# A change to a kernel

A Trainium2 kernel in raw Bass. Each change is traced through the code before it is run; then its result is given, and at the end why.

## The inputs

From the reference program:

~~~python
D_MODEL = 1024
BATCH = 1
SEQ = 256
DEPTH = 2
GRID_W = 64
CTX_LEN = 256
MLA_HEADS = 8
QK_NOPE = 64
QK_ROPE = 32
V_HEAD = 64
Q_LORA = 384
KV_LORA = 256
CONV_CH = 256
CONV_WIDTH = 31
SC_CH = 256
SC_WIDTH = 3
N_BRANCH = 3
D_FF = int(math.ceil(8 * D_MODEL / 3 / 256)) * 256
N_MOD = 6
ROPE_THETA = 10000.0
EPS = 1e-6
Q_BLOCK = 128
Q_A_END = Q_LORA
KV_A_END = Q_A_END + KV_LORA + QK_ROPE
GLU_END = KV_A_END + 2 * CONV_CH
SC_END = GLU_END + 3 * SC_CH
GATE_END = SC_END + N_BRANCH * D_MODEL
IN_COLS = GATE_END
kernel_name = 'hybrid_mla_conformer_shortconv_dit'
_drawn_inputs = setup_inputs
def setup_inputs(seed: int = 0) -> dict:
    key = jax.random.key(seed)
    ks = iter(jax.random.split(key, 32))
    def nrm(shape, scale):
        return jax.random.normal(next(ks), shape, jnp.float32) * scale
    def gain(shape):
        return 1.0 + nrm(shape, 0.02)
    return {
        'x': nrm((BATCH, SEQ, D_MODEL), 1.0),
        'c': nrm((BATCH, D_MODEL), 1.0),
        'ctx': nrm((BATCH, CTX_LEN, D_MODEL), 1.0),
        'c_ctx': nrm((D_MODEL,), 1.0),
        'w_mod': nrm((DEPTH, D_MODEL, N_MOD * D_MODEL), 0.5 * D_MODEL ** -0.5),
        'b_mod': nrm((DEPTH, N_MOD * D_MODEL), 0.01),
        'ln1_g': gain((DEPTH, D_MODEL)),
        'w_in': nrm((DEPTH, D_MODEL, IN_COLS), D_MODEL ** -0.5),
        'q_a_norm_g': gain((DEPTH, Q_LORA)),
        'w_q_b': nrm((DEPTH, Q_LORA, MLA_HEADS * (QK_NOPE + QK_ROPE)), Q_LORA ** -0.5),
        'kv_a_norm_g': gain((DEPTH, KV_LORA)),
        'w_kv_b': nrm((DEPTH, KV_LORA, MLA_HEADS * (QK_NOPE + V_HEAD)), KV_LORA ** -0.5),
        'w_mla_o': nrm((DEPTH, MLA_HEADS * V_HEAD, D_MODEL), (MLA_HEADS * V_HEAD) ** -0.5),
        'conv_dw': nrm((DEPTH, CONV_WIDTH, CONV_CH), CONV_WIDTH ** -0.5),
        'conv_dw_b': nrm((DEPTH, CONV_CH), 0.01),
        'conv_ln_g': gain((DEPTH, CONV_CH)),
        'conv_ln_b': nrm((DEPTH, CONV_CH), 0.01),
        'w_conv_o': nrm((DEPTH, CONV_CH, D_MODEL), CONV_CH ** -0.5),
        'sc_dw': nrm((DEPTH, SC_WIDTH, SC_CH), SC_WIDTH ** -0.5),
        'w_sc_o': nrm((DEPTH, SC_CH, D_MODEL), SC_CH ** -0.5),
        'w_o': nrm((DEPTH, D_MODEL, D_MODEL), D_MODEL ** -0.5),
        'ln2_g': gain((DEPTH, D_MODEL)),
        'w_ff1': nrm((DEPTH, D_MODEL, D_FF), D_MODEL ** -0.5),
        'w_ff3': nrm((DEPTH, D_MODEL, D_FF), D_MODEL ** -0.5),
        'w_ff2': nrm((DEPTH, D_FF, D_MODEL), D_FF ** -0.5),
        'final_g': gain((D_MODEL,)),
    }
def setup_inputs(seed=0):
    import zlib
    import numpy as np
    out = dict(_drawn_inputs(seed))
    spreads = {}
    factors = {'ctx': 4.631,
     'b_mod': 3.288,
     'ln1_g': 5.147,
     'q_a_norm_g': 27.337,
     'w_q_b': 2.718,
     'kv_a_norm_g': 26.359,
     'conv_dw_b': 64.0,
     'conv_ln_g': 200.0,
     'conv_ln_b': 200.0,
     'ln2_g': 21.222,
     'final_g': 23.082}
    for name, (base, spread) in spreads.items():
        noise = np.random.default_rng([zlib.crc32(name.encode()), seed]).standard_normal(out[name].shape)
        drawn = base * np.exp(spread * noise) if base else spread * noise
        out[name] = __import__('jax').numpy.asarray(drawn.astype(out[name].dtype))
    for name, factor in factors.items():
        out[name] = (out[name] * factor).astype(out[name].dtype)
    return out
~~~

## The kernel

This version passes the check below. Parts that the changes do not touch are left out, as marked.

~~~python
import math
from contextlib import ExitStack, contextmanager
import concourse.bass as bass
from concourse import mybir
D = 1024
SEQ = 256
DEPTH = 2
HEADS, NOPE, ROPE, VH = 8, 64, 32, 64
QL, KVL = 384, 256
CH = 256
TAPS, SC_TAPS = 31, 3
FF = 2816
GRID_W = 64
EPS = 1e-6
P = 128
DT = D // P
T = 2 * SEQ
# ... lines 18 to 22 left out
SCALE = (NOPE + ROPE) ** -0.5
# ... lines 24 to 28 left out
TURN = 16
STEPS = 8
STEP_AFTER = (5, 8, 11, 14)
BRANCH_FOLDS = [10, 11, 18, 19, 22, 23, 26, 27]
FF_VECTORS = [(0, 5, 2), (1, 0, 2), (1, 1, 2), (1, 2, 1), (1, 3, 1), (1, 4, 1), (1, 5, 1)]
# ... lines 34 to 42 left out
PART = DT // PARTS
LN1, LN2, QG, KVG, CB, LNG, LNB, CDW, SCW = 0, 8, 16, 19, 21, 23, 25, 27, 27 + 2 * TAPS
# ... lines 45 to 55 left out
AHEAD = 3
# ... lines 57 to 78 left out
    before = [(t, t.n, k) for t, k in steps]
    with eng.Fori(0, times) as i:
        for t, _, k in before:
# ... lines 82 to 88 left out
        self.bank, self.done, self.before, self.drained = bank, done, before, drained
class Place:
    def __init__(self):
        self.chunk, self.tiles, self.operand, self.unit, self.duo, self.square, self.added, self.heads, self.gates, self.mod = (Tally() for _ in range(10))
        self.turn = self.layers = self.fours = 0
# ... lines 94 to 99 left out
    def tile(self):
        b = self.ring % 4
        self.ring += 1
        before = self.uses[b].now()
        return Tile(b, self.tiles.next(), before, self.uses[b].next())
    @contextmanager
    def loop(self, eng, times, chunks=0, tiles=0, operands=0, units=0, duos=0, squares=0, heads=0, gates=0, mods=0, extra=()):
        self.ring = 0
        steps = [(self.chunk, chunks), (self.tiles, tiles), (self.operand, operands),
                 (self.unit, units), (self.duo, duos), (self.square, squares), (self.heads, heads), (self.gates, gates), (self.mod, mods), *extra]
        steps += [(u, (tiles - b + 3) // 4 if tiles > b else 0) for b, u in enumerate(self.uses)]
# ... lines 111 to 114 left out
def build(nc, x, c, ctx_in, c_ctx, w_mod, b_mod, ln1_g, w_in, q_a_norm_g, w_q_b, kv_a_norm_g,
# ... lines 116 to 120 left out
    with stack:
        def sb(name, shape, dt=F32):
            return stack.enter_context(nc.sbuf_tensor(name, shape, dt))
        def sem(name):
            return stack.enter_context(nc.semaphore(name))
        X = sb("X", [P, DT, T])
        Wraw = sb("Wraw", [P, SLOTS, SLOT])
        Whi = sb("Whi", [P, SLOTS, SLOT], F32R)
        Wlo = sb("Wlo", [P, SLOTS, SLOT], F32R)
        Hhi = sb("Hhi", [P, DT, T], F32R)
        Hlo = sb("Hlo", [P, DT, T], F32R)
        G = sb("G", [P, DT, T])
        Uhi = sb("Uhi", [P, 9, T], F32R)
        Ulo = sb("Ulo", [P, 9, T], F32R)
        QT, CT0, AT0, CO0, SO0 = 0, 3, 5, 0, 2
        ATT = sb("ATT", [P, 7 * T])
# ... lines 137 to 140 left out
        PR = sb("PR", [P, 2, T])
# ... lines 142 to 144 left out
        U = sb("U", [P, 2, 2, SEQ + 2 * PAD])
        ACC = sb("ACC", [P, 2, T])
        C = sb("C", [P, 2, 2, SEQ + 2])
        BG = sb("BG", [P, 2, T])
        V = sb("V", [P, 4, HEADS * VH])
        SQ, TG = V[:, 0:2, :], V[:, 2:4, :]
        SUM = sb("SUM", [P, T])
        ROOT = sb("ROOT", [P, T])
        RT = sb("RT", [P, 4])
        LINES = sb("LINES", [P, 2, D])
        GATE_ROW, GAIN_ROW = LINES[:, 0, :], LINES[:, 1, :]
        RSTD = sb("RSTD", [P, T])
        Z = sb("Z", [P, 2, T])
        TAB = sb("TAB", [P, 2, T])
        COS, SIN = TAB[:, 0, :], TAB[:, 1, :]
# ... lines 160 to 165 stand in the diff
        AV = sb("AV", [P, DT, 2])
        CTH = sb("CTH", [P, 16])
        CS = sb("CS", [P, 2, DT])
        CV = sb("CV", [P, DT, 32])
        WARM = sb("WARM", [P, 8])
        NM = sb("NM", [P, 2])
        RS = sb("RS", [P, 2])
        RR = sb("RR", [P, 2])
# ... lines 174 to 196 left out
        S = [stack.enter_context(nc.psum_tensor(f"scores{b}", [P, T], F32)) for b in range(2)]
        PT = stack.enter_context(nc.psum_tensor("probsT", [P, T], F32))
        PV = stack.enter_context(nc.psum_tensor("attended", [P, T], F32))
        BY_TOKEN = [(S[0], S[1]), (PT, PV)]
        XT = G[:, 0:4, :]
        def channel_block(i, j):
            return 2 * (i % 2) + j
        def down_order():
            return [(0, (18, 19)), (1, (18, 19)), (2, (18, 19)), (0, (20, 21)), (1, (20, 21)), (2, (20, 21)), (3, (18, 19, 20, 21))]
        x_in = [sem("x_in"), sem("ctx_in")]
        x_squared = sem("x_squared")
# ... lines 208 to 213 stand in the diff
        padded = sem("padded")
        raw_in = [sem(f"raw_in{b}") for b in range(SLOTS)]
        values_in = sem("values_in")
        fours_in = sem("fours_in")
        slot_free = sem("slot_free")
        hi_done = sem("hi_done")
        lo_done = [sem(f"lo_done{b}") for b in range(SLOTS)]
# ... lines 221 to 228 left out
        selector = sem("selector")
        mod_rows = sem("mod_rows")
        mod_cols = sem("mod_cols")
        mod_done = sem("mod_done")
        tile_done = sem("tile_done")
        drained = [sem(f"drained{b}") for b in range(4)]
        sq_done = sem("sq_done")
        sq_summed = sem("sq_summed")
        root_done = sem("root_done")
# ... lines 238 to 251 left out
        pool_step = sem("pool_step")
# ... lines 253 to 272 left out
        def parts(kind, slot):
# ... lines 274 to 280 left out
            if kind == "rope":
                both = Whi[:, slot, 0:DT * 2 * ROPE].rearrange("p (g e n) -> p g e n", g=DT, e=2)
                src = Wraw[:, slot, 0:DT * ROPE].rearrange("p (g n) -> p g n", g=DT)
                return [(src, both[:, :, 0, :], both[:, :, 1, :])]
# ... lines 285 to 293 left out
        def split_hi(act, at, kind):
# ... lines 295 to 305 left out
            if at.tiles.n:
                act.wait_ge(tile_done, at.tiles.now())
            for raw, hi, _ in parts(kind, slot):
# ... lines 309 to 311 left out
        def split_lo(eng, mine, at, kind):
            slot = at.chunk.n % SLOTS
            if slot % 2 == mine if at.split_by_slot else mine:
                eng.wait_ge(hi_done, at.chunk.now() + 1)
                for raw, hi, lo in parts(kind, slot):
                    last = eng.tensor_tensor(lo, raw, hi.bitcast(F32), ALU.subtract)
                last.then_inc(lo_done[slot], 1)
# ... lines 319 to 324 stand in the diff
            return Z[:, i // 2 % 2, half[i % 2]]
        def by_stream(ap, l):
            return ap.rearrange("p (s n) -> p s n", s=2)[:, 0:NS[l], :]
        def duos_of(l):
            return [(s * SEQ + q * P, 2 * s, 4 - 2 * s) for s in range(NS[l]) for q in range(2)]
        def stat_root(l, k):
            return k + 1 + (1 if l == 0 and k == 4 else 2 if l else 0) + 5 * l
        @block.sync
        def _(sp):
            at = Place()
            def load(w, row0, k, col, width):
# ... lines 336 to 341 left out
                sp.dma_start(Wraw[:, slot, 0:k * width].rearrange("p (k n) -> p k n", k=k),
                             w[row0:row0 + k * P, bass.ds(col, width)].rearrange(
# ... lines 344 to 384 left out
            for l in range(DEPTH):
# ... lines 386 to 471 left out
                def loaded():
# ... lines 473 to 476 left out
                    for n in range(len(FF_FOLDS)):
                        if sent == (3 if n < MSLOTS else min(FF_FOLDS[n - MSLOTS] + 7, LAST_FF)):
                            of, v, _ = FF_VECTORS[n // STEPS]
# ... lines 480 to 496 left out
            for b, h, src, ready, n in ((0, 0, 0, out_scaled, 1), (0, 1, 1, out_scaled, 2),
                                        (1, 0, 4, out_ready, 1), (1, 1, 3, out_scaled, 3)):
                sp.wait_ge(ready, n)
                sp.dma_start(out[0, b * P:(b + 1) * P, h * T:(h + 1) * T], X[:, src, :]).then_inc(stored, 16)
            sp.wait_ge(stored, 64)
        @block.gpsimd
        def _(pool):
            at = Place()
            step = Tally()
            def mark(ins):
                ins.then_inc(pool_step, 1)
                return step.next()
            v = mark(pool.memset(IDN[:, :], 0.0))
            pool.memset(CV[:, :, :], 0.0).then_inc(consts, 1)
            pool.memset(ONES[:, :], 1.0).then_inc(consts, 1)
            mark(pool.memset(ROWSEL[:, :], 0.0))
            pool.wait_ge(pool_step, v)
            pool.affine_select(out=IDN[:, :], in_=IDN[:, :], compare_op=ALU.not_equal, fill=1.0,
# ... lines 515 to 520 stand in the diff
                v = mark(pool.memset(SUM[:, :], 0.0))
                pool.wait_ge(pool_step, v)
            def add_square(n):
                slot = at.square.n % 2
                if at.added.n:
                    pool.wait_ge(sq_summed, at.added.n)
                pool.wait_ge(sq_done, at.square.n + 1)
                pool.tensor_tensor(SUM[:, 0:n], SUM[:, 0:n], SQ[:, slot, 0:n], ALU.add).then_inc(sq_summed, 1)
                at.square.next()
                at.added.next()
            def add_halves():
                for s in range(2):
                    look()
                    slot = at.square.n % 2
                    pool.wait_ge(sq_summed, at.added.n)
                    pool.wait_ge(sq_done, at.square.n + 1)
                    pool.tensor_tensor(SUM[:, half[s]], SUM[:, half[s]], SQ[:, slot, half[s]],
                                       ALU.add).then_inc(sq_summed, 1)
                    at.square.n += 2
                    at.added.next()
            def look(kind="plain"):
                split_lo(pool, 0, at, kind)
            for _ in range(AHEAD):
# ... lines 544 to 548 left out
            for l in range(DEPTH):
                TQ = NS[l] * SEQ
                nxt = ahead(projection_kinds(l), HEAD_KINDS)
                def step_in():
                    look(next(nxt))
                clear_sum(stat_root(l, 0))
                if l == 0:
                    next(nxt)
                for _ in range(5 if l else 4):
                    step_in()
                at.square.n += 2
                for _ in range(2):
                    add_square(TQ)
                    step_in()
                at.square.next()
                for _ in range(9):
                    step_in()
# ... lines 566 to 580 left out
                clear_sum(stat_root(l, 2))
# ... lines 582 to 586 left out
                else:
                    look()
                    at.square.next()
                for g, n in enumerate(FF_GROUPS if l == 0 else []):
                    last = g == len(FF_GROUPS) - 1
                    with at.loop(pool, n // 2, chunks=4):
                        for _ in range(4):
                            look()
                    if last:
                        clear_sum(stat_root(l, 4))
# ... lines 597 to 600 left out
                    else:
                        with at.loop(pool, 2, chunks=4):
                            for _ in range(4):
                                look()
        @block.scalar
        def _(act):
# ... lines 607 to 609 left out
            def copy_out(dst, n=T, func=ACT.Copy, scale=1.0, m=P):
                t = at.tile()
                act.wait_ge(tile_done, t.done)
                act.activation(dst, banks[t.bank][0:m, 0:n], func, scale=scale).then_inc(drained[t.bank], 1)
                return t
            def square(src, n, i, count):
                slot = at.square.n % 2
                if i >= 2:
                    act.wait_ge(sq_summed, at.added.n + i - 1)
                if i == count - 1 and count > 2:
                    at.added.n += count - 1
                act.activation(SQ[:, slot, 0:n], src, ACT.Square).then_inc(sq_done, 1)
                at.square.next()
            def root(n, width):
                t = at.tile()
# ... lines 625 to 630 stand in the diff
                act.activation(WARM[:, w:w + 1], ONES[:, 0:1], ACT.Sqrt)
            def mod_row(part=None):
                n = P if part is not None else T if at.turn == PARTS else T // 2
                if at.turn == PARTS:
                    act.wait_ge(mod_used, TURN)
                elif part is None:
                    act.wait_ge(summed, at.turn - PARTS)
                else:
                    act.wait_ge(first_used, part + 1)
                if at.turn:
                    act.wait_ge(mod_cols, at.turn)
                act.activation(ROW[:, 0:n], S[0][:, 0:n], ACT.Copy).then_inc(mod_rows, 1)
                at.turn += 1
            def operand(dst, src, z=True, scale=1.0):
# ... lines 645 to 647 left out
                act.activation(dst, src, ACT.Copy, scale=scale).then_inc(op_hi, 1)
                at.operand.next()
            def normed_h(l, mod, n_streams, blocks=range(DT)):
                for k in blocks:
                    for s in range(n_streams):
                        at.z += 1
                        act.wait_ge(z_done, at.z)
                        last = act.activation(Hhi[:, k, half[s]], Z[:, k % 2, half[s]], ACT.Identity,
                                              bias=MOD[:, l, mod * DT + k, s:s + 1])
# ... lines 657 to 662 left out
            for row, v in ((LN1, ln1_g), (LN2, ln2_g), (QG, q_a_norm_g), (KVG, kv_a_norm_g),
# ... lines 664 to 671 left out
            for _ in range(2 * DT):
# ... lines 673 to 675 left out
            for i in range(4):
# ... lines 677 to 679 left out
                act.activation(flat((SQ, Z)[i % 2]), flat(G[:, 2 * i:2 * i + 2, :]), ACT.Square,
                               accum_out=XS[:, 0, i:i + 1]).then_inc(x_squared, 1)
            act.wait_ge(x_squared, 4)
            act.activation(XS[:, 1, :], XS[:, 0, :], ACT.Sqrt, bias=EPS, scale=1.0 / D).then_inc(root_done, 1)
            act.wait_ge(drained[cond.bank], cond.drained)
            act.activation(CTH[:, :], PAR[:, 3, CVEC:CVEC + 2 * DT], ACT.Tanh, scale=0.5).then_inc(cond_tanh, 1)
            act.wait_ge(x_spread, 1)
            act.activation(RSTD[:, :], PV[:, :], ACT.Copy).then_inc(x_norm, 1)
# ... lines 688 to 691 left out
            for l in range(DEPTH):
# ... lines 693 to 702 left out
                def step_in():
                    look(next(nxt))
                for j in range(2):
                    if l or j:
                        step_in()
                    t = at.tile()
                    act.wait_ge(tile_done, t.done)
                    square(banks[t.bank][:, :], T, j, 2)
                step_in()
                copy_out(TG[:, 0, 0:TQ], TQ, ACT.Tanh, 0.5)
                step_in()
                at.tile()
                step_in()
# ... lines 716 to 736 stand in the diff
                    act.wait_ge(drained[glu[j].bank], glu[j].drained)
                    copy_out(TG[:, j, 0:TQ], TQ)
                product = []
                for j in range(2):
                    step_in()
                    product.append(at.tile())
                for j in range(2):
                    step_in()
# ... lines 745 to 753 left out
                def queries_out(t):
                    act.wait_ge(tile_done, t.done)
                    act.activation(Qb[0:NOPE, 0, 0:TQ], banks[t.bank][0:NOPE, 0:TQ], ACT.Copy,
                                   scale=SCALE).then_inc(q_nope, 1)
                    act.activation(Qb[0:NOPE, 1, 0:TQ], banks[t.bank][NOPE:2 * NOPE, 0:TQ], ACT.Copy,
                                   scale=SCALE).then_inc(drained[t.bank], 1)
                def gate_out(t, m):
                    act.wait_ge(tile_done, t.done)
                    act.activation(G[:, m, 0:TQ], banks[t.bank][:, 0:TQ], ACT.Tanh, scale=0.5).then_inc(drained[t.bank], 1)
# ... lines 763 to 772 left out
                def pair(p):
                    last, looks = p == PAIRS - 1, iter(pair_looks(p))
                    at.ring = 0
                    def exps(d):
                        kt = duos[d][2]
                        for h in range(2):
# ... lines 779 to 781 left out
                            act.activation(PR[:, h, 0:kt * P], S[h][:, 0:kt * P], ACT.Exp, bias=NM[:, h:h + 1],
                                           accum_out=RS[:, h:h + 1]).then_inc(exp_done, 1)
                    def copies(d, heads=range(2)):
                        kt = duos[d][2]
                        for h in heads:
# ... lines 787 to 789 left out
                            act.activation(PTs[:, h, 0:kt * P], PT[:, 0:kt * P], ACT.Copy).then_inc(turned_copied, 1)
# ... lines 791 to 811 left out
                    act.activation(Uhi[:, p + AT0, 0:TQ], PV[:, 0:TQ], ACT.Copy).then_inc(op_hi, 1)
# ... lines 813 to 861 left out
                def merged_out(i):
                    for k in (2 * i, 2 * i + 1):
                        if k == DT - 1:
                            act.wait_ge(tile_done, at.tiles.now() - 2)
# ... lines 866 to 877 left out
                def seam(next_l, mod):
                    def half_square(t, m, s):
                        slot = at.square.n % 2
                        act.wait_ge(drained[t.bank], t.drained)
                        if s == 0:
                            act.wait_ge(sq_summed, at.added.n + m - 1)
                        act.activation(SQ[:, slot, half[s]], X[:, m, half[s]], ACT.Square).then_inc(sq_done, 1)
                        at.square.next()
                    def half_root(s):
                        t = at.tile()
                        act.wait_ge(tile_done, t.done)
                        act.activation(ROOT[:, half[s]], banks[t.bank][:, half[s]], ACT.Sqrt, bias=EPS,
                                       scale=1.0 / D).then_inc(root_done, 1)
                    def half_h(k, s):
                        at.z += 1
                        act.wait_ge(z_done, at.z)
                        act.activation(Hhi[:, k, half[s]], z_part(k), ACT.Identity,
                                       bias=MOD[:, next_l, mod * DT + k, s:s + 1]).then_inc(op_hi, 1)
# ... lines 896 to 925 left out
                if l:
# ... lines 927 to 931 left out
                    for i in range(FF_PAIRS + 1):
                        if i < FF_PAIRS:
                            for j in range(2):
# ... lines 935 to 937 left out
                                act.activation(TG[:, j, 0:TQ], banks[t.bank][:, 0:TQ], ACT.Tanh,
                                               scale=0.5).then_inc(gate_tanh, 1)
# ... lines 940 to 961 left out
                for g, n in enumerate(FF_GROUPS):
                    last = g == len(FF_GROUPS) - 1
                    def hidden(i):
                        for j in range(2):
# ... lines 966 to 968 left out
                            act.activation(TG[:, j, 0:TQ], banks[t.bank][:, 0:TQ], ACT.Tanh,
                                           scale=0.5).then_inc(gate_tanh, 1)
# ... lines 971 to 996 left out
            for b in range(2):
# ... lines 998 to 1004 left out
                act.activation(RT[:, b:b + 1], XS[:, 0, 2 * b + 1:2 * b + 2], ACT.Sqrt,
                               bias=XS[:, 1, b:b + 1]).then_inc(root_done, 1)
            act.wait_ge(fin_gain, 1)
            act.wait_ge(fin_root, 2)
            act.activation(X[:, 4, :], X[:, 4, :], ACT.Copy, scale=RT[:, 3:4]).then_inc(out_ready, 1)
        @block.vector
        def _(dve):
# ... lines 1012 to 1014 left out
            def mark(ins):
                ins.then_inc(dve_step, 1)
                return step.next()
# ... lines 1018 to 1031 left out
            def mod_add_part(part):
                at.turn += 1
                dve.wait_ge(mod_cols, at.turn)
                here = slice(part * PART, (part + 1) * PART)
                for s in range(2):
                    last = dve.tensor_tensor(
                        MOD[:, 0, 0:TURN, s].rearrange("p (h k) -> p h k", h=2)[:, :, here],
                        PT[:, 0:P].rearrange("p (h k r) -> p h k r", h=2, k=PART)[:, :, :, s],
                        PAR[:, 2, 0:TURN].rearrange("p (h k) -> p h k", h=2)[:, :, here], add)
                last.then_inc(mod_done, 1)
# ... lines 1042 to 1063 left out
            def mod_add_vector(l, v, streams):
                at.turn += 1
                dve.wait_ge(mod_cols, at.turn)
                a = l * NMOD * DT
                for s in range(streams):
                    last = dve.tensor_tensor(
                        MOD[:, l, v * DT:(v + 1) * DT, s].rearrange("p (j b) -> p b j", b=2),
                        PT[:, 0:T // 2].rearrange("p (b j r) -> p b j r", b=2, j=4)[:, :, :, s],
                        PAR[:, 2, a + v * DT:a + (v + 1) * DT].rearrange("p (j b) -> p b j", b=2), add)
                last.then_inc(mod_done, 1)
            def mod_add(l, turn):
                at.turn += 1
                dve.wait_ge(mod_cols, at.turn)
                first = turn * TURN
                for s in range(2):
                    last = dve.tensor_tensor(
                        MOD[:, l, first:first + TURN, s].rearrange("p (j c) -> p c j", c=4),
                        PT[:, :].rearrange("p (c j r) -> p c j r", c=4, j=4)[:, :, :, s],
                        PAR[:, 2, first + l * NMOD * DT:first + l * NMOD * DT + TURN].rearrange("p (j c) -> p c j", c=4), add)
                last.then_inc(mod_done, 1)
            def take_root(n, roots, t=None):
                t = t or at.tile()
                settle()
# ... lines 1087 to 1092 stand in the diff
                    ins = [dve.scalar_tensor_tensor(dst, src, scale, hi.bitcast(F32), mult, sub)]
                elif shift is not None:
                    ins = [dve.scalar_tensor_tensor(dst[:, h], src[:, h], b, hi[:, h].bitcast(F32), add, sub)
                           for h, b in shift]
                else:
                    ins = [dve.tensor_tensor(dst, src, hi.bitcast(F32), sub)]
                ins[-1].then_inc(op_lo, 1)
                at.operand.next()
            def gains(l, mod, gain, n_streams, a=0, b=DT):
                settle()
                dve.wait_ge(mod_done, at.turn)
                for s in range(n_streams):
                    mark(dve.scalar_tensor_tensor(AV[:, a:b, s], MOD[:, l, (mod + 1) * DT + a:(mod + 1) * DT + b, s], 1.0,
                                                  PAR[:, l, gain + a:gain + b], add, mult))
            def normed_h(l, mod, n_streams, a=0, b=DT):
# ... lines 1108 to 1111 left out
                for k in range(a, b):
                    settle()
                    for s in range(n_streams):
                        dve.scalar_tensor_tensor(Z[:, k % 2, half[s]], X[:, k, half[s]], AV[:, k, s:s + 1],
                                                 RSTD[:, half[s]], mult, mult).then_inc(z_done, 1)
# ... lines 1117 to 1119 left out
            def seam(residual, look, l, mod, gain):
                def half_root(s, roots):
                    t = at.tile()
                    settle()
                    dve.wait_ge(root_done, roots)
                    dve.reciprocal(RSTD[:, half[s]], ROOT[:, half[s]]).then_inc(drained[t.bank], 1)
                    through(t)
                def half_low(k, s):
                    low(Hlo[:, k, half[s]], z_part(k), Hhi[:, k, half[s]],
                        shift=[(slice(None), MOD[:, l, mod * DT + k, s:s + 1])])
                def half_h(s, between):
                    settle()
                    made = at.operand.now()
                    for k in range(DT):
                        if k >= 4:
                            dve.wait_ge(op_lo, made + k - 3)
                        dve.scalar_tensor_tensor(z_part(k), X[:, k, half[s]], AV[:, k, s:s + 1],
                                                 RSTD[:, half[s]], mult, mult).then_inc(z_done, 1)
# ... lines 1138 to 1143 left out
                roots = stat_root(0, 4) if mod else stat_root(1, 0)
                at.square.n += DT + 2
                residual(WHOLE, 0)
                look()
                residual(WHOLE + 1, 0)
                gains(l, mod, gain, 2)
                half_root(0, roots - 1)
# ... lines 1151 to 1163 stand in the diff
                low_part(tiles - 1)
            def keep_raw(k, n):
                t = full()
                dve.wait_ge(sq_done, at.square.next())
                dve.tensor_copy(G[:, k, 0:n], banks[t.bank][:, 0:n]).then_inc(drained[t.bank], 1)
            dve.wait_ge(consts, 3)
            for i in range(2 * DT):
# ... lines 1171 to 1173 left out
                if i == ROOT_AFTER:
                    dve.wait_ge(root_done, 1)
                    mark(dve.reciprocal(XS[:, 2, :], XS[:, 1, :]))
                    after_all()
                    for j in range(4):
                        last = dve.tensor_scalar(ROOT[:, j * P:(j + 1) * P], IDN[:, :], XS[:, 2, j:j + 1], None, mult)
                    last.then_inc(x_diag, 1)
            t = full()
            dve.tensor_copy(PAR[:, 3, 0:CVEC + 2 * DT], banks[t.bank][:, 0:CVEC + 2 * DT]).then_inc(
                drained[t.bank], 1)
            t = full()
            for b, n in enumerate((ROWS, ROWS, 2 * NMOD * DT)):
                last = dve.tensor_copy(PAR[:, b, 0:n], banks[t.bank][:, b * P:b * P + n])
# ... lines 1187 to 1190 left out
            mark(dve.scalar_tensor_tensor(CSf, CTH[:, :], 1.0, PAR[:, 3, CVEC:CVEC + 2 * DT], add, mult))
# ... lines 1192 to 1199 left out
            for l in range(DEPTH):
# ... lines 1201 to 1211 left out
                def step_in():
                    look(next(nxt))
                for j in range(2):
                    if l or j:
                        step_in()
                    keep_raw(j, T)
                step_in()
                tanh_g = [at.tile()]
                step_in()
# ... lines 1221 to 1224 left out
                mark(dve.tensor_copy(a, banks[t.bank][ROPE:2 * ROPE, :]))
                after_all()
                dve.tensor_tensor(b, banks[t.bank][0:ROPE, :], a, add).then_inc(drained[t.bank], 1)
                through(t)
                mark(dve.stream_shuffle(a, b, SWAP))
                after_all()
                mark(dve.tensor_tensor(b, b, COS[0:ROPE, :], mult))
                mark(dve.tensor_tensor(a, a, SIN[0:ROPE, :], mult))
                after_all()
                mark(dve.tensor_tensor(KR, a, b, add))
# ... lines 1235 to 1254 stand in the diff
                                             by_stream(banks[t.bank][:, :], l), add, mult).then_inc(
                                                 drained[t.bank], 1)
                through(t)
                def tap(w, start):
                    for j in range(2):
                        dve.wait_ge(dve_step, step.now() - 1)
                        mark(dve.scalar_tensor_tensor(
                            by_stream(ACC[:, j, :], l), U[:, j, 0:NS[l], bass.ds(start, SEQ)],
                            PAR[:, l, bass.ds(w + j, 1)], by_stream(ACC[:, j, :], l), mult, add))
                for j in range(2):
                    mark(dve.tensor_scalar(by_stream(ACC[:, j, :], l), U[:, j, 0:NS[l], 0:SEQ],
                                           PAR[:, l, CDW + j:CDW + j + 1], None, mult))
                gates = []
                for j in range(2):
                    step_in()
                    gates.append(at.tile())
                    tap(CDW + 2 * (j + 1), j + 1)
                for j in range(2):
                    step_in()
# ... lines 1274 to 1278 left out
                for w in range(SC_TAPS):
                    for j in range(2):
                        wt = PAR[:, l, SCW + 2 * w + j:SCW + 2 * w + j + 1]
                        src, acc = C[:, j, 0:NS[l], w:w + SEQ], by_stream(Z[:, j, :], l)
                        if w == 0:
                            mark(dve.tensor_scalar(acc, src, wt, None, mult))
                        else:
                            dve.wait_ge(dve_step, step.now() - 1)
                            mark(dve.scalar_tensor_tensor(acc, src, wt, acc, mult, add))
                for j in range(2):
                    step_in()
# ... lines 1290 to 1292 left out
                    mark(dve.tensor_tensor(BG[:, j, 0:TQ], BG[:, j, 0:TQ], Z[:, j, 0:TQ], mult))
                if l == 0:
                    dve.wait_ge(mod_rows, at.turn + 1)
                after_all()
                for h in range(2):
                    mark(dve.tensor_copy(Kb[64:96, h, :], KR))
                duos = duos_of(l)
                def rope_products():
# ... lines 1301 to 1304 left out
                    mark(dve.scalar_tensor_tensor(Z[:, 0, 0:TQ], banks[t.bank][:, 0:TQ], SCALE, COS[:, 0:TQ], mult, mult))
                    dve.stream_shuffle(Z[:, 1, 0:TQ], banks[t.bank][:, 0:TQ], SWAP).then_inc(drained[t.bank], 1)
                    through(t)
                    mark(dve.scalar_tensor_tensor(Z[:, 1, 0:TQ], Z[:, 1, 0:TQ], SCALE, SIN[:, 0:TQ], mult, mult))
# ... lines 1309 to 1475 left out
                for j in range(WHOLE if l == 0 else DT):
                    if j == 0:
                        look_and_fold()
                        if l == 0:
                            dve.wait_ge(mod_done, at.turn)
# ... lines 1481 to 1527 left out
                for g, n in enumerate(FF_GROUPS):
# ... lines 1529 to 1534 left out
                    def tile_over():
                        if looked - 2 in FF_SUMS:
                            mod_add_vector(*FF_VECTORS[FF_SUMS.index(looked - 2)])
                            dve.wait_ge(mod_done, at.turn)
# ... lines 1539 to 1570 left out
            def token_sum(b):
                dve.wait_ge(fin_sq, 2 * b + 1)
                dve.tensor_scalar(XS[:, 1, b:b + 1], XS[:, 0, 2 * b:2 * b + 1], EPS, None, add).then_inc(fin_sum, 1)
            def token_root(b):
                dve.wait_ge(root_done, roots + b + 1)
                dve.reciprocal(RT[:, 2 + b:3 + b], RT[:, b:b + 1]).then_inc(fin_root, 1)
# ... lines 1577 to 1598 left out
        def _(pe):
# ... lines 1600 to 1622 left out
            def normed(k):
                return Hhi[:, k, :], Hlo[:, k, :]
# ... lines 1625 to 1635 left out
            def tile_of(m, k, ops, o0, n, ready=None, width=None):
                _, last = gemm(chunk(), width or m, 0, m, k, ops, o0, n, ready)
                last.then_inc(tile_done, 1)
            def tiles_together(slots, ns, ready, before={}, inside={}, ops=normed):
                tiles = [new_tile() for _ in slots]
# ... lines 1641 to 1667 left out
            def seam_tiles(k, ops, ready):
                slots = [chunk() for _ in range(2)]
                squares, added = at.square.n, at.added.n
                def half_total(t, s):
                    pe.wait_ge(sq_summed, added + DT - 1 + s)
                    pe.matmul(banks[t.bank][:, half[s]], ONES[:, :], SUM[:, half[s]], start=True, stop=False)
                    pe.wait_ge(sq_done, squares + DT + 2 * s)
# ... lines 1675 to 1687 left out
            def staggered_tiles(ready, context_total, third_whole):
                slots = [chunk() for _ in range(2)]
                tiles = [new_tile() for _ in range(2)]
# ... lines 1691 to 1714 left out
                else:
                    half_product(tiles[2], slots[2], DT, H, 0, 0, DT - 1, ready)
                    together(1, slots[:2], tiles[:2])
                    half_product(tiles[2], slots[2], DT, H, 0, DT - 1, DT, ready).then_inc(tile_done, 1)
# ... lines 1719 to 1728 left out
            def opening(ready):
                slots = [chunk() for _ in range(AHEAD)]
                tiles = [new_tile() for _ in range(AHEAD)]
                def high(j, some=range(AHEAD)):
                    pe.wait_ge(op_hi, ready + j + 1)
                    for q in some:
                        w, dst = slice(j * P, (j + 1) * P), banks[tiles[q].bank][:, :]
                        pe.matmul(dst, Whi[:, slots[q], w], Hhi[:, j, :], start=j == 0, stop=False)
                        pe.matmul(dst, Wlo[:, slots[q], w], Hhi[:, j, :], start=False, stop=False)
                def low(j, some=range(AHEAD)):
                    pe.wait_ge(op_lo, ready + j + 1)
                    for q in some:
                        last = pe.matmul(banks[tiles[q].bank][:, :], Whi[:, slots[q], j * P:(j + 1) * P], Hlo[:, j, :],
# ... lines 1742 to 1775 left out
            def first_tiles(ns, ready, before={}, inside={}, ops=normed):
                slots = [chunk() for _ in ns]
                tiles_together(slots, ns, ready, before, inside, ops)
            def total(n, count):
                t, last = new_tile(), (at.square.n - 1) % 2
                if count > 2:
                    at.added.n += count - 1
                    pe.wait_ge(sq_summed, at.added.n)
                    pe.matmul(banks[t.bank][:, 0:n], ONES[:, :], SUM[:, 0:n], start=True, stop=False)
                else:
                    pe.wait_ge(sq_done, at.square.n - 1)
                    pe.matmul(banks[t.bank][:, 0:n], ONES[:, :], SQ[:, 1 - last, 0:n], start=True, stop=False)
# ... lines 1788 to 1793 stand in the diff
                for _ in range(2):
                    m, n = at.mod.n % MSLOTS, at.mod.n
                    pe.wait_ge(mod_in[m], 16 * (n // MSLOTS + 1))
                    raw.append(mod_slot(m, "projection"))
                    at.mod.next()
                for j in range(4):
                    last = pe.matmul(S[0][32 * j:32 * (j + 1), :], CV[:, k, :],
                                     raw[j // 2][:, (j % 2) * T:(j % 2 + 1) * T], start=k == 0, stop=k == STEPS - 1)
                    if j % 2:
                        last.then_inc(mod_used, 1)
            def over_inputs(streams, acc):
                n = T // 2
                pe.wait_ge(mod_rows, at.turn)
                for s in range(streams):
                    for j in range(4):
                        last = pe.matmul(S[0][32 * j:32 * (j + 1), 0:n], ROWSEL[:, 31 - s:63 - s],
# ... lines 1810 to 1817 left out
            def first_steps(part):
                if part:
                    pe.wait_ge(mod_rows, part)
                for k in range(STEPS):
# ... lines 1822 to 1824 left out
                    for j in range(4):
                        last = pe.matmul(S[0][32 * j:32 * (j + 1), 0:P], CV[:, k, :], raw[:, j * P:(j + 1) * P],
# ... lines 1827 to 1834 left out
            def gate_row():
                pe.wait_ge(mod_done, at.turn)
# ... lines 1837 to 1842 left out
            def down_product(q, slot, u, f):
                b, h = divmod(q, 2)
                tokens, dst, w = slice(b * P, (b + 1) * P), BY_TOKEN[b][h][:, :], slice(h * T, (h + 1) * T)
# ... lines 1846 to 1848 left out
            def mod_turn(blocks=4):
                if at.turn:
                    pe.wait_ge(mod_done, at.turn)
                at.turn += 1
                pe.wait_ge(mod_rows, at.turn)
                for f in range(blocks):
                    last = pe.transpose(PT[:, f * P:(f + 1) * P], ROW[:, f * P:(f + 1) * P], IDN[:, :])
                last.then_inc(mod_cols, 1)
            pe.wait_ge(consts, 3)
            pe.wait_ge(selector, 1)
            def keep_busy(n):
                for _ in range(n):
                    pe.matmul(S[1][:, 0:P], ONES[:, :], ONES[:, :], start=True, stop=True)
            keep_busy(WARMING)
            for i in range(2 * DT):
# ... lines 1864 to 1867 left out
                for j in range(2):
                    src = G[:, 4 * g + 2 * j + k // 4, (k % 4) * P:(k % 4 + 1) * P]
                    last = pe.transpose(banks[t.bank][:, j * P:(j + 1) * P], src, IDN[:, :])
# ... lines 1871 to 1876 left out
            for j in range(4):
                last = pe.matmul(PV[:, j * P:(j + 1) * P], ONES[:, :], ROOT[:, j * P:(j + 1) * P], start=True, stop=True)
# ... lines 1879 to 1890 left out
            for l in range(DEPTH):
# ... lines 1892 to 1901 left out
                at.square.n += 2
                def projection(n):
                    nonlocal seen
                    tile_of(P, DT, H, 0, n, o)
                    if l == 0 and seen in STEP_AFTER:
                        if seen == STEP_AFTER[0]:
                            pe.wait_ge(mod_rows, at.turn)
                        mod_step()
                        mod_step()
                    seen += 1
                if l:
                    slot, t = chunk(), new_tile()
                    for j in range(DT):
# ... lines 1915 to 1928 stand in the diff
                    last.then_inc(tile_done, 1)
                    return t
                def query_tile(slot, what):
                    wq = [w[:, slot, what * 3 * P:(what + 1) * 3 * P].rearrange("p (k n) -> p k n", k=3)
                          for w in (Whi, Wlo)]
                    t = new_tile()
                    split_product(banks[t.bank][:, 0:TQ], 3,
                                  lambda k: (wq[0][:, k, :], wq[1][:, k, :],
                                             Uhi[:, QT + k, 0:TQ], Ulo[:, QT + k, 0:TQ])).then_inc(tile_done, 1)
# ... lines 1938 to 1945 left out
                for tt in range(4):
                    t, cols = new_tile(), slice(tt * P, (tt + 1) * P)
                    split_product(banks[t.bank][:, :], 2,
                                  lambda k: (Uhi[:, CT0 + k, cols], Ulo[:, CT0 + k, cols],
# ... lines 1950 to 1955 left out
                def gate_parts(*ends):
                    slot, t, j = chunk(), new_tile(), 0
                    for end in ends:
                        for j in range(j, end):
                            w, dst = slice(j * P, (j + 1) * P), banks[t.bank][:, 0:TQ]
# ... lines 1961 to 1964 left out
                        if end == DT:
                            last.then_inc(tile_done, 1)
                        yield
                def scores(d, h):
# ... lines 1969 to 1978 left out
                    pe.matmul(S[h][:, 0:kt * P], Qb[0:NOPE + ROPE, h, col:col + P],
                              Kb[0:NOPE + ROPE, h, k0 * P:(k0 + kt) * P], start=True, stop=True).then_inc(qk_done, 1)
                def turn(d, h):
# ... lines 1982 to 1984 left out
                    for k in range(duos[d][2]):
                        last = pe.transpose(PT[:, k * P:(k + 1) * P], PR[:, h, k * P:(k + 1) * P], IDN[:, :])
# ... lines 1987 to 2042 left out
                def mla(ready=None):
                    slot = chunk()
                    tiles = [new_tile() for _ in range(2)]
# ... lines 2046 to 2191 left out
~~~

## The check

Each version is built for the chip and then run in the instruction-level simulator with its race detector on. The run must end, and the outputs must be finite and agree with the reference within bounds. A version can fail by a data race, a semaphore race, a deadlock, NaN or inf, wrong values, a read of memory that it has not written, or a refusal by the build. The simulator fills memory that was never written with NaN and refuses most reads of bytes that still belong to an earlier tile. The race detector takes semaphore waits and drains, with what follows from them, as order. Queue order serves between TensorE's matmuls and transposes, except in the row-tile case below; on another engine it does not order a compute instruction's write after an earlier compute instruction's read, whatever the distance. It also counts as data races, when nothing orders them, two engines on one PSUM bank and 32-partition quadrant, reads included; two matmuls from different row tiles of one tiling mode into one bank and quadrant; and two Pool instructions in which different Q7 cores both read or both write the same 16 partitions, the cores being counted from each operand's start partition. A wait on an engine's compute instruction covers its earlier compute instructions. Most reads of SBUF or PSUM bytes last written under another tensor's name are refused, padding included.

## Change 1, to the kernel above

~~~diff
--- before.py
+++ after.py
@@ -160,6 +160,7 @@
         IDN = sb("IDN", [P, P])
         ONES = sb("ONES", [P, P])
         ROWSEL = sb("ROWSEL", [P, 64])
+        PICK = sb("PICK", [P, 4, P])
         PAR = sb("PAR", [P, 4, P])
         XS = PAR[:, 3, P // 2:P // 2 + 12].rearrange("p (a n) -> p a n", a=3)
         MOD = sb("MOD", [P, DEPTH, NMOD * DT, 2])
@@ -208,6 +209,9 @@
         x_diag = sem("x_diag")
         x_spread = sem("x_spread")
         x_norm = sem("x_norm")
+        stat_sum = sem("stat_sum")
+        inverse_done = sem("inverse_done")
+        stat_spread = sem("stat_spread")
         shared_in = sem("shared_in")
         vec_in = sem("vec_in")
         consts = sem("consts")
@@ -319,6 +323,10 @@
             at.chunk.next()
         def merged(k):
             return (Uhi[:, SO0 + k, :], Ulo[:, SO0 + k, :]) if k < DT - 1 else (Hhi[:, k, :], Hlo[:, k, :])
+        def packed(what, n):
+            a = what * P
+            return slice(a, a + n // 4), slice(2 * P + a, 2 * P + a + n // 4)
+        SPREAD = [PV, PT]
         NS = [2, 1]
         half = [slice(s * SEQ, (s + 1) * SEQ) for s in range(2)]
         def z_part(i):
@@ -515,6 +523,11 @@
                                base=0, pattern=[[-1, P]], channel_multiplier=1).then_inc(consts, 1)
             pool.wait_ge(pool_step, step.now())
             pool.memset(ROWSEL[:, 31:32], 1.0).then_inc(selector, 1)
+            v = mark(pool.memset(PICK[:, :, :], 0.0))
+            pool.wait_ge(pool_step, v)
+            for g in range(4):
+                pool.memset(PICK[32 * g:32 * g + 1, g, :], 1.0).then_inc(selector, 1)
+                pool.wait_ge(selector, g + 2)
             def clear_sum(roots):
                 if roots:
                     pool.wait_ge(root_done, roots)
@@ -625,6 +638,10 @@
                 act.wait_ge(tile_done, t.done)
                 act.activation(ROOT[:, 0:n], banks[t.bank][:, 0:n], ACT.Sqrt, bias=EPS,
                                scale=1.0 / width).then_inc(root_done, 1)
+            def packed_root(l, what, n, width):
+                here, _ = packed(what, n)
+                act.wait_ge(stat_sum, 2 * l + what + 1)
+                act.activation(ROOT[:, here], S[1][:, here], ACT.Sqrt, bias=EPS, scale=1.0 / width).then_inc(root_done, 1)
             warmed = iter(range(8))
             def load_sqrt():
                 w = next(warmed)
@@ -716,21 +733,23 @@
                 for j in range(3):
                     t = at.tile()
                     if j == 0:
-                        root(T, KVL)
+                        packed_root(l, 0, T, KVL)
                     act.wait_ge(tile_done, t.done)
                     square(banks[t.bank][:, 0:TQ], TQ, j, 3)
                     if j < 2:
                         step_in()
                 step_in()
                 copy_out(TG[:, 1, 0:TQ], TQ, ACT.Tanh, 0.5)
-                root(TQ, QL)
+                packed_root(l, 1, TQ, QL)
                 for k in range(2):
                     operand(Uhi[:, CT0 + k, :], Z[:, k % 2, :])
+                step_in()
                 for k in range(3):
                     operand(Uhi[:, QT + k, 0:TQ], Z[:, k % 2, 0:TQ])
                 glu = []
                 for j in range(2):
-                    step_in()
+                    if j:
+                        step_in()
                     glu.append(at.tile())
                 for j in range(2):
                     step_in()
@@ -1087,6 +1106,10 @@
                 dve.wait_ge(root_done, roots)
                 dve.reciprocal(RSTD[:, 0:n], ROOT[:, 0:n]).then_inc(drained[t.bank], 1)
                 through(t)
+            def packed_inverse(l, what, n):
+                here, to = packed(what, n)
+                dve.wait_ge(root_done, stat_root(l, 1 + what))
+                dve.reciprocal(ROOT[:, to], ROOT[:, here]).then_inc(inverse_done, 1)
             def low(dst, src, hi, scale=None, shift=None):
                 dve.wait_ge(op_hi, at.operand.now() + 1)
                 if scale is not None:
@@ -1151,13 +1174,14 @@
                 half_h(0, {0: lambda: residual(WHOLE, 1), 1: lambda: residual(WHOLE + 1, 1), 2: look})
                 half_root(1, roots)
                 half_h(1, {})
-            def normed(l, n, tiles, raw0, to, gain):
+            def normed(l, n, tiles, raw0, to, gain, what):
                 def low_part(k):
                     low(Ulo[:, to + k, 0:n], Z[:, k % 2, 0:n], Uhi[:, to + k, 0:n])
+                dve.wait_ge(stat_spread, 2 * l + what + 1)
                 for k in range(tiles):
                     settle()
                     dve.scalar_tensor_tensor(Z[:, k % 2, 0:n], G[:, raw0 + k, 0:n],
-                                             PAR[:, l, gain + k:gain + k + 1], RSTD[:, 0:n],
+                                             PAR[:, l, gain + k:gain + k + 1], SPREAD[what][:, 0:n],
                                              mult, mult).then_inc(z_done, 1)
                     if k:
                         low_part(k - 1)
@@ -1235,20 +1259,21 @@
                 step_in()
                 keep_raw(2, TQ)
                 step_in()
-                of_keys = at.tile()
                 keep_raw(3, TQ)
                 step_in()
-                take_root(T, stat_root(l, 1), of_keys)
+                packed_inverse(l, 0, T)
                 keep_raw(4, TQ)
                 step_in()
                 tanh_g.append(at.tile())
-                normed(l, T, 2, 0, CT0, KVG)
-                take_root(TQ, stat_root(l, 2))
-                normed(l, TQ, 3, 2, QT, QG)
+                normed(l, T, 2, 0, CT0, KVG, 0)
+                packed_inverse(l, 1, TQ)
+                step_in()
+                normed(l, TQ, 3, 2, QT, QG, 1)
                 if l == 0:
                     dve.wait_ge(padded, 2)
                 for j in range(2):
-                    step_in()
+                    if j:
+                        step_in()
                     t = full()
                     dve.wait_ge(drained[tanh_g[j].bank], tanh_g[j].drained)
                     dve.scalar_tensor_tensor(U[:, j, 0:NS[l], PAD:PAD + SEQ], by_stream(TG[:, j, :], l), 1.0,
@@ -1788,6 +1813,34 @@
                 pe.wait_ge(sq_done, at.square.n)
                 pe.matmul(banks[t.bank][:, 0:n], ONES[:, :], SQ[:, last, 0:n],
                           start=False, stop=True).then_inc(tile_done, 1)
+            def packed_total(what, n, count):
+                here, _ = packed(what, n)
+                c, last = n // 4, (at.square.n - 1) % 2
+                if count > 2:
+                    at.added.n += count - 1
+                    pe.wait_ge(sq_summed, at.added.n)
+                    first = SUM
+                else:
+                    pe.wait_ge(sq_done, at.square.n - 1)
+                    first = SQ[:, 1 - last, :]
+                for src, end in ((first, False), (SQ[:, last, :], True)):
+                    if end:
+                        pe.wait_ge(sq_done, at.square.n)
+                    for g in range(4):
+                        ins = pe.matmul(S[1][32 * g:32 * (g + 1), here], ONES[:, 0:32], src[:, g * c:(g + 1) * c],
+                                        start=not end, stop=end)
+                ins.then_inc(stat_sum, 1)
+            def spread(l, what, n):
+                _, at_inverse = packed(what, n)
+                c = n // 4
+                pe.wait_ge(inverse_done, 2 * l + what + 1)
+                pe.wait_ge(selector, 5)
+                if what:
+                    pe.wait_ge(mod_done, at.turn)
+                for g in range(4):
+                    ins = pe.matmul(SPREAD[what][:, g * c:(g + 1) * c], PICK[:, g, :], ROOT[:, at_inverse],
+                                    start=True, stop=True)
+                ins.then_inc(stat_spread, 1)
             def mod_step():
                 k = at.mod.n // 2
                 raw = []
@@ -1915,14 +1968,17 @@
                         last = rotation(slot, t, j, o)
                     last.then_inc(tile_done, 1)
                 projection(TQ)
-                total(T, 2)
+                packed_total(0, T, 2)
                 for _ in range(2):
                     projection(TQ)
+                spread(l, 0, T)
                 at.square.n += 3
                 projection(TQ)
-                total(TQ, 3)
-                for _ in range(8):
+                packed_total(1, TQ, 3)
+                for i in range(8):
                     projection(TQ)
+                    if i == 0:
+                        spread(l, 1, TQ)
                 at.operand.n += DT + 5
                 def keys_tile():
                     t, last = gemm(chunk(), P, 0, P, 2, O, CT0, T)
~~~

### Trace

1. The hunks, in order.
- SBUF `PICK` [128, 4, 128] fp32 is added.
- Semaphores `stat_sum`, `inverse_done`, `stat_spread` are added.
- `packed(what, n)` gives two column slices; `SPREAD = [PV, PT]`.
- Pool: `PICK` is zeroed, then four one-partition memsets each raise `selector`.
- ScalarE: `packed_root` reads `S[1]`, writes `ROOT`, raises `root_done`.
- ScalarE: two `root` calls become `packed_root`; one `step_in()` moves ahead of the query operands.
- VectorE: `packed_inverse` reads and writes `ROOT`, raises `inverse_done`.
- VectorE: `normed` reads `SPREAD[what]` instead of `RSTD`, after `stat_spread`.
- VectorE: `of_keys` and two `take_root` calls go; one `step_in()` moves.
- TensorE: `packed_total` writes `S[1]`; `spread` writes `PV` or `PT`.
- TensorE: two `total` calls are replaced, two `spread` calls are added.

2. Slices, with T = 512. TQ is 512 for l = 0 and 256 for l = 1. what = 0: here 0:128, to 256:384. what = 1, l = 0: here 128:256, to 384:512. what = 1, l = 1: here 128:192, to 384:448. All lie inside 512 columns and are disjoint. `PICK` adds 2 KiB per partition; the SBUF total cannot be formed, since constants such as `SLOTS` and `SLOT` are left out.

3. `PICK` and `selector`. The memsets start at partitions 0, 32, 64, 96. The first follows `pool.wait_ge(pool_step, v)`, and each later one follows `pool.wait_ge(selector, g + 2)`, so no two are in flight together. Can `pe.wait_ge(selector, 1)` now be met by a `PICK` increment instead of the `ROWSEL` one? The zeroing memset comes after the `ROWSEL` memset on Pool, and the wait on it covers earlier Pool instructions. The values 1 to 5 therefore arrive in one order, and `pe.wait_ge(selector, 5)` covers all of `PICK`.

4. Tile ring. TensorE drops two `new_tile()` calls per layer (in `total`), ScalarE two `at.tile()` calls (in `root`), VectorE `of_keys` and the one in the second `take_root`. All three drop two, and the remaining tiles keep their order: three query tiles, tanh tile, two glu tiles. The `step_in()` count is unchanged on both engines.

5. Arithmetic of `packed_total`. Group g writes partitions 32g to 32g+31 with sums for tokens g·c to (g+1)·c. The four `start=True` matmuls fall in four quadrants of one bank. The Trainium skill, "PSUM — Partial Sum Buffer", states that groups in different quadrants of a bank are independent and that `first_mm` clears bits, not data. The second pass accumulates properly, and what = 1 leaves columns 0:128 intact. All have K = 128 from partition 0, so they are column tiles of one row tile. `spread` picks partition 32g and broadcasts it to columns g·c onward, which restores token order. Its four matmuls are single start/stop groups.

6. Semaphore values. `stat_sum`, `inverse_done` and `stat_spread` each rise twice per layer; the waits `2 * l + what + 1` are 1, 2, 3, 4. `root_done` keeps its count: `stat_root(0, 1)` = 2, `stat_root(0, 2)` = 3, `stat_root(1, 1)` = 9, `stat_root(1, 2)` = 10, the same arguments as before. Each producer's increment 2 depends on a chain through increment 1, so the counts are unambiguous.

7. Bank `S[1]`. TensorE writes it in `packed_total(0)`, ScalarE reads it in `packed_root(l, 0)` after `stat_sum`. Does `packed_total(1)` collide with that read in the same bank and quadrants? `spread(l, 0, T)` is issued before it and holds `pe.wait_ge(inverse_done, 2 * l + 1)`; the reciprocal waited on `root_done`, which the read raises. That chain orders them. The later `scores` write to `S[1]` follows `spread(l, 1)`, whose `inverse_done` wait covers the second read. Earlier users: `keep_busy` is TensorE. For l = 1, the layer 0 `Exp` reads precede ScalarE's `square`, which `pe.wait_ge(sq_done, ...)` covers.

8. `ROOT`. ScalarE writes 0:128 at l = 0. Earlier TensorE reads (`ROOT[:, j * P:(j + 1) * P]` into `PV`) precede the matmul raising `stat_sum`, and matmuls complete in order per the Trainium skill, "TensorE: Matmul & The Clock Gate". At l = 1 the earlier reader is `half_root`'s reciprocal; `packed_root` follows tiles built on the normed H that this reciprocal feeds. The VectorE write to 256:384 after its own `half_root(1)` read is ordered by the same chain through `root_done`. The next seam's writes to `ROOT` wait on later `tile_done` values. Source and destination of `packed_inverse` do not overlap.

9. `SQ` reuse. `square(.., j = 0, 3)` overwrites a slot that `packed_total(0)` reads; ScalarE has just waited on `stat_sum` in `packed_root`, which replaces the old `tile_done` wait. The later `V` uses follow `packed_root(l, 1)` likewise.

10. `PV`. Before `spread(l, 0)`: ScalarE's copy `RSTD <- PV` at the start, and later reads in layer 0, precede its `packed_root`, covered through `inverse_done`. VectorE's earlier reads precede `packed_inverse`. After: VectorE reads `PV` in `normed`, one PSUM input, which is legal. The next TensorE write comes in attention, after `keys_tile` and the query tiles, which consume the `Ulo` operands produced behind those reads. The `ready` waits of `gemm` are left out.

11. `PT`. The readers before `spread(l, 1)` are the `mod_add` family on VectorE. `pe.wait_ge(mod_done, at.turn)` covers those of past turns, and `inverse_done` covers every earlier VectorE instruction. Can a `mod_turn` transpose land while `normed(.., 1)` reads? `projection` calls only `mod_step`, which writes `S[0]`. The next `mod_turn` is not printed; in the printed lines none stands between `spread` and `keys_tile`, and `dve.wait_ge(mod_rows, at.turn + 1)` comes well after `normed`. Whether `look` hides a `mod_add` lagging behind `at.turn` is left out; TensorE already needs `mod_rows` at `at.turn` at `seen == 5`.

12. Cycles. `spread(l, 0)` needs `packed_inverse(l, 0)`, behind `keep_raw(3)`, which needs query tile 1 and its square; TensorE issued that tile before. Query tile 2 is also issued first. `spread(l, 1)` follows the first glu tile; it needs `packed_root(l, 1)`, behind the tanh `copy_out`, already issued. The first glu tile's chunk must be split before VectorE reaches `normed(.., 1)`. With `AHEAD = 3` the looks run ahead, and the moved `step_in()` precedes that `normed`. On ScalarE the moved look waits `tile_done` at `at.tiles.now()`, the tanh tile, which is done; the query operands wait behind it on `z_done`. VectorE's moved look needs ScalarE's `hi_done`, behind the key operands that `normed(.., 0)` feeds. No cycle forms. `Z` reuse between the two `normed` calls rests on `low`'s `op_hi` wait and `settle()`.

13. Weighing. No certain fault was found. Open points are the SBUF total and the unseen placement of `mod_turn`. The riskiest new access is TensorE's second write to `S[1]` against ScalarE's read of the same bank, closed by `pe.wait_ge(inverse_done, 2 * l + what + 1)` in `spread(l, 0, T)`. The version is expected to pass; a race on `PT` is the likeliest alternative.

Verdict before the run: it passes the check (chance of passing: 77 in 100).

### Result

The version passed the check. It also gave the right result on a Trainium2 chip.

## Why change 1 passed

A near version failed with a data race:

~~~text
PsumBankConflict: PSUM bank conflict (core 0): PE WRITE(attended) and the earlier PE WRITE(attended) both use PSUM bank 7, partitions 0-31, and nothing orders them: the earlier instruction is PE instruction #383 and engine PE is only synchronized with PE instructions through #354. PSUM collision: two Tensor Engine matmuls from different row tiles (stationary operands at SBUF partitions 0 and 32, tiling mode 32x128) write the same PSUM bank quadrant (partitions 0-127 and 0-127) without ordering. The PE array runs different row tiles of one tiling mode concurrently; on trn2 this is NRT error 1004 (PSUM_COLLISION) at 4 or more fp32 columns per matmul and silently wrong sums at 1-2 columns.
[cut]
~~~

From that version to this one:

~~~diff
--- before.py
+++ after.py
@@ -161,4 +161,5 @@
         ONES = sb("ONES", [P, P])
         ROWSEL = sb("ROWSEL", [P, 64])
+        PICK = sb("PICK", [P, 4, P])
         PAR = sb("PAR", [P, 4, P])
         XS = PAR[:, 3, P // 2:P // 2 + 12].rearrange("p (a n) -> p a n", a=3)
@@ -523,4 +524,9 @@
             pool.wait_ge(pool_step, step.now())
             pool.memset(ROWSEL[:, 31:32], 1.0).then_inc(selector, 1)
+            v = mark(pool.memset(PICK[:, :, :], 0.0))
+            pool.wait_ge(pool_step, v)
+            for g in range(4):
+                pool.memset(PICK[32 * g:32 * g + 1, g, :], 1.0).then_inc(selector, 1)
+                pool.wait_ge(selector, g + 2)
             def clear_sum(roots):
                 if roots:
@@ -1829,9 +1835,10 @@
                 c = n // 4
                 pe.wait_ge(inverse_done, 2 * l + what + 1)
+                pe.wait_ge(selector, 5)
                 if what:
                     pe.wait_ge(mod_done, at.turn)
                 for g in range(4):
-                    ins = pe.matmul(SPREAD[what][:, g * c:(g + 1) * c], ONES[32 * g:32 * g + 1, :],
-                                    ROOT[32 * g:32 * g + 1, at_inverse], start=True, stop=True)
+                    ins = pe.matmul(SPREAD[what][:, g * c:(g + 1) * c], PICK[:, g, :], ROOT[:, at_inverse],
+                                    start=True, stop=True)
                 ins.then_inc(stat_spread, 1)
             def mod_step():
~~~

The most fragile place was `spread`, where four TensorE matmuls write one PSUM bank on all 128 partitions with no wait between them. The near version used `ONES[32 * g:32 * g + 1, :]` and `ROOT[32 * g:32 * g + 1, at_inverse]`, so its operands started at partitions 0, 32, 64 and 96: four row tiles. The message names stationary operands at partitions 0 and 32, tiling mode 32x128, both writing `attended` (`PV`, that is `SPREAD[0]`), so #383 and its successor are likely g = 0 and g = 1 of `spread(l, 0, T)`. The rule is in the message and in the Trainium skill, "PSUM — Partial Sum Buffer": different row tiles of one tiling mode may not write one bank and quadrant at once, even in disjoint columns, and queue order does not keep them apart. The two agree. The passing line `pe.matmul(SPREAD[what][:, g * c:(g + 1) * c], PICK[:, g, :], ROOT[:, at_inverse], start=True, stop=True)` contracts over all 128 partitions from partition 0, so every g is the same row tile and queue order serves. The selection moved into the data: `PICK[:, g, :]` is 1.0 on partition 32g only, complete before use through `pe.wait_ge(selector, 5)`.

The trace in hindsight. The forecast was right. No single step decided it. Step 5 applied the row-tile test to `packed_total` ("column tiles of one row tile") but not to `spread`, whose matmuls it called "single start/stop groups"; the risk that the near run shows stayed unnamed, and step 13 ranked the `S[1]` write first. Step 3 closed `PICK` and `selector` correctly. One sentence of step 11 is false: it names only the `mod_add` family on VectorE as readers of `PT` before `spread(l, 1)`, but for l = 1 ScalarE has also read it in layer 0's attention, in `act.activation(PTs[:, h, 0:kt * P], PT[:, 0:kt * P], ACT.Copy)`. The wait on `inverse_done` covers that read too, through `root_done` and `packed_root(l, 1, TQ, QL)`, so the conclusion stands. Steps 7, 8, 10, 11 and 12 rested partly on left-out lines, among them the bodies of `look`, `gemm`, `settle`, and the place of `mod_turn`. The pass settles the SBUF total and shows no race on `PT`.

To carry over. When a change adds back-to-back matmuls into one PSUM bank and quadrant, check the start partition of each matmul's operands: slices starting at 0, 32, 64, 96 are different row tiles, and in one tiling mode, with nothing ordering them, they collide even in disjoint columns. Full-height operands from partition 0, with a one-hot stationary matrix, keep them in one row tile.
